# A change to a kernel

A Trainium2 kernel in Tile for eight cores. Each change is traced through the code before it is run; then its result is given, and at the end why.

## The inputs

From the reference program:

~~~python
D_MODEL = 1024
BATCH = 1
SEQ = 2048
DEPTH = 1
GRID_W = 64
CTX_LEN = 256
POOL_WIDTH = 512
POOL_WINDOWS = (2, 4, 8, 16)
POOL_GROUPS = len(POOL_WINDOWS)
POOL_GROUP_DIM = POOL_WIDTH // POOL_GROUPS
MLSTM_HEADS = 4
QK_HEAD_DIM = 64
V_HEAD_DIM = 128
QK_WIDTH = MLSTM_HEADS * QK_HEAD_DIM
MLSTM_WIDTH = MLSTM_HEADS * V_HEAD_DIM
N_GATES = 4 * MLSTM_HEADS
MIX_WIDTH = POOL_WIDTH + MLSTM_WIDTH
IN_WIDTH = POOL_WIDTH + 2 * QK_WIDTH + 2 * MLSTM_WIDTH + N_GATES
CONV_W = 3
CHUNK = 64
D_FF = -(-8 * D_MODEL // (3 * 256)) * 256
EPS = 1e-6
kernel_name = 'hybrid_pool_mlstm_dit_block'
_drawn_inputs = setup_float32
def setup_float32(seed: int = 0) -> dict:
    key = jax.random.key(0)
    ks = jax.random.split(key, 20)
    f32 = jnp.float32
    nrm = lambda k, shape, s: jax.random.normal(k, shape, f32) * s
    gate_i = nrm(ks[7], (DEPTH, 2 * MLSTM_HEADS), 0.1)
    gate_f = 3.0 + 3.0 * jax.random.uniform(ks[8], (DEPTH, 2 * MLSTM_HEADS), f32)
    return {
        'x': nrm(ks[0], (BATCH, SEQ, D_MODEL), 1.0),
        'c': nrm(ks[1], (BATCH, D_MODEL), 1.0),
        'ctx': nrm(ks[2], (BATCH, CTX_LEN, D_MODEL), 1.0),
        'c_ctx': nrm(ks[3], (D_MODEL,), 1.0),
        'w_ada': nrm(ks[4], (DEPTH, D_MODEL, 6 * D_MODEL), D_MODEL ** -0.5),
        'b_ada': nrm(ks[5], (DEPTH, 6 * D_MODEL), 0.02),
        'norm1': 1.0 + nrm(ks[6], (DEPTH, D_MODEL), 0.02),
        'w_in': nrm(ks[9], (DEPTH, D_MODEL, IN_WIDTH), D_MODEL ** -0.5),
        'conv_qk': nrm(ks[10], (DEPTH, CONV_W, 2 * QK_WIDTH), CONV_W ** -0.5),
        'gate_bias': jnp.concatenate([gate_i, gate_f], axis=-1),
        'pool_w': nrm(ks[11], (DEPTH, POOL_GROUPS, POOL_GROUP_DIM, POOL_GROUP_DIM), POOL_GROUP_DIM ** -0.5),
        'pool_scale': 1.0 + nrm(ks[12], (DEPTH, POOL_WIDTH), 0.02),
        'head_norm': 1.0 + nrm(ks[13], (DEPTH, MLSTM_WIDTH), 0.02),
        'w_out': nrm(ks[14], (DEPTH, MIX_WIDTH, D_MODEL), MIX_WIDTH ** -0.5),
        'norm2': 1.0 + nrm(ks[15], (DEPTH, D_MODEL), 0.02),
        'w_up': nrm(ks[16], (DEPTH, D_MODEL, 2 * D_FF), D_MODEL ** -0.5),
        'w_down': nrm(ks[17], (DEPTH, D_FF, D_MODEL), D_FF ** -0.5),
        'norm_f': 1.0 + nrm(ks[18], (D_MODEL,), 0.02),
    }
def setup_float32(seed=0):
    import zlib
    import numpy as np
    out = dict(_drawn_inputs(seed))
    spreads = {}
    factors = {'ctx': 22.919,
     'c_ctx': 11.539,
     'norm1': 5.38,
     'pool_scale': 6.681,
     'head_norm': 64.0,
     'norm2': 14.811,
     'norm_f': 8.294}
    for name, (base, spread) in spreads.items():
        noise = np.random.default_rng([zlib.crc32(name.encode()), seed]).standard_normal(out[name].shape)
        drawn = base * np.exp(spread * noise) if base else spread * noise
        out[name] = __import__('jax').numpy.asarray(drawn.astype(out[name].dtype))
    for name, factor in factors.items():
        out[name] = (out[name] * factor).astype(out[name].dtype)
    return out
def setup_inputs():
    return {k: jnp.asarray(v).astype(jnp.bfloat16) for k, v in setup_float32(0).items()}
~~~

## The kernel

This version passes the check below. Parts that the changes do not touch are left out, as marked.

~~~python
import numpy as np
import ml_dtypes
import concourse.bass as bass
from concourse import mybir
from concourse.libnrt import ArmIdentity, PhysicalAddress, get_dma_mask_from_physical
F32 = mybir.dt.float32
BF = mybir.dt.bfloat16
AF = mybir.ActivationFunctionType
OP = mybir.AluOpType
AX = mybir.AxisListType
GROUPS = [list(range(8))]
EPS = 1e-6
# ... lines 13 to 17 left out
def _const_bf():
# ... lines 19 to 22 left out
    mb = np.where(s >= t, 0.0, 1.0e30)
# ... lines 24 to 68 left out
def kernel(tc, ins, outs):
    nc = tc.nc
    x, c, ctx, c_ctx = ins["x"], ins["c"], ins["ctx"], ins["c_ctx"]
    out = outs[0]
    wada = ins["w_ada"]
    pid = nc.partition_id()
# ... lines 75 to 78 left out
    LN8 = float(np.log(8.0))
    pers = tc.tile_pool(name="pers", bufs=1)
    wk_pool = tc.tile_pool(name="work", bufs=3)
    ps = tc.tile_pool(name="ps", bufs=6, space=bass.MemoryType.PSUM)
    mopool = tc.tile_pool(name="mo", bufs=2, space=bass.MemoryType.PSUM)
    wpool = tc.tile_pool(name="wup", bufs=1)
    with pers as P, wk_pool as W, ps as PS, mopool as MO, wpool as WP, \
            tc.manual_schedule(engines={mybir.EngineType.PE, mybir.EngineType.Activation, mybir.EngineType.DVE,
                                     mybir.EngineType.Pool}):
        def bank(shape=(128, 512), dt=F32):
            return PS.tile(list(shape), dt, tag="bank", name="bank")
        def mobank(shape=(128, 512), dt=F32):
            return MO.tile(list(shape), dt, tag="mo", name="mo")
        def rstd(ss, n, w, bias):
            r = W.tile([128, 8], F32, name="rstd")
            nc.scalar.activation(r[:, 0:w], ss, AF.Ln, scale=1.0 / n, bias=bias)
            nc.scalar.activation(r[:, 0:w], r[:, 0:w], AF.Exp, scale=-0.5)
            return r
        early = tc.tile_pool(name="early", bufs=1)
        with early as E:
# ... lines 99 to 103 left out
            ident, mask_f, mask_b = cbf[:, 0:128], cbf[:, 128:256], cbf[:, 256:384]
            xt = P.tile([128, 2, 1024], BF, name="xt")
            xt_src = x[0, bass.ds(pid * 256, 256), :].rearrange("(t p) d -> p t d", p=128)
            for t in range(2):
# ... lines 108 to 120 stand in the diff
            r0 = 0
            for src, n in rsrc:
                nc.gpsimd.dma_start(rows[r0:r0 + n, :], src.rearrange("(a b) -> a b", b=128))
                r0 += n
            nc.gpsimd.dma_start(rows[72:84, :], ins["conv_qk"][0].rearrange("j (a b) -> (j a) b", b=128))
            tab = P.tile([128, 96], F32, name="tab")
            nc.sync.dma_start(tab[:], tab_d[bass.ds(pid * 128, 128), :])
            win_src = ins["w_in"][0].rearrange("(k p) f -> p k f", p=128)
            def load_cols(tile, c0, n, step):
                for a in range(0, 8, step):
                    nc.sync.dma_start(tile[:, a:a + step], win_src[:, a:a + step, c0:c0 + n])
            wg = E.tile([128, 8, 16], BF, name="wg")
# ... lines 133 to 143 stand in the diff
            nc.sync.dma_start(cf[:], cf_d[:, :])
            id32 = cf[:]
            wv = E.tile([128, 8, 512], BF, name="wv", tag="V")
            load_cols(wv, 1024, 512, 1)
# ... lines 148 to 151 left out
            wa2_src = wada[0, :, bass.ds(pid * 512 + 2048, 512)].rearrange("(k p) f -> p k f", p=128)
# ... lines 153 to 156 left out
            wq = E.tile([128, 8, 256], BF, name="wq", tag="Q")
            load_cols(wq, 512, 256, 2)
# ... lines 159 to 172 left out
            wup = []
# ... lines 174 to 182 left out
            wz = W.tile([128, 512], BF, name="to", bufs=2)
# ... lines 184 to 189 left out
            epst = P.tile([128, 1], F32, name="epst")
# ... lines 191 to 201 left out
            mb = [E.tile([64, 2, 256], F32, name=f"mb{s}") for s in range(2)]
            ends = [E.tile([64, 2], F32, name=f"ends{s}") for s in range(2)]
# ... lines 204 to 208 left out
            vxc = E.tile([128, 2, 129], BF, name="vxc")
# ... lines 210 to 240 left out
            nc.scalar.copy(m1s[:], m1[:].rearrange("p a b -> p (a b)"))
            m1all = E.tile([128, 8, 4], F32, name="m1all")
            with tc.collective(replica_groups=GROUPS, shared_outs=[m1all[:]], sems=1) as cc:
                (rs,) = cc.sems
                inc = cc.remote_dma_broadcast_einops(m1all[:], m1s[:], remote_sem=rs, repeat="R p f -> S p R f")
                cc.wait_inc(rs, inc, acquire=[m1all[:]])
            tr_tile(txs, xn, 1)
            rp = bank((128, 100), BF)
            nc.tensor.transpose(rp[:, 84:100], xh[:], ident[0:16, 0:16])
            nc.tensor.transpose(rp[:, 0:84], rows[:], ident[0:84, 0:84])
            jh = W.tile([16, 128], BF, name="jh", bufs=1)
            sh = E.tile([16, 3], F32, name="sh")
            nc.scalar.activation(jh[:], xh[:], AF.Square, accum_out=sh[:, 2:3])
            par = P.tile([128, 100], F32, name="par")
            nc.vector.tensor_copy(par[:], rp[:])
# ... lines 256 to 262 stand in the diff
            convh = P.tile([128, 12], F32, name="convh")
            nc.vector.tensor_scalar(convh[:], par[:, 72:84], 0.5, None, OP.mult)
            for ty in range(2):
# ... lines 266 to 271 left out
            nc.gpsimd.memset(vxc[:, :, 128:129], 1.0)
            nc.gpsimd.memset(ones_bf[:], 1.0)
            md1 = E.tile([128, 16, 2], F32, name="md1")
            nc.vector.tensor_tensor(md1[:], m1all[:].rearrange("p r (f v) -> p (r f) v", v=2),
                                    badaT[:, 0:16].unsqueeze(2).to_broadcast([128, 16, 2]), OP.add)
            A1 = E.tile([128, 8, 2], F32, name="A1")
            nc.vector.scalar_tensor_tensor(A1[:], md1[:, 8:16, :], 1.0, n1T.unsqueeze(2).to_broadcast([128, 8, 2]), OP.add, OP.mult)
            B1 = md1[:, 0:8, :]
            hx = E.tile([128, 8, 258], BF, name="hx")
            hc = E.tile([128, 8, 256], BF, name="hc")
            def evac_h(txs_, dst, off, v, ks=range(8)):
                for k in ks:
                    src = txs_[k // 4][:, k % 4].rearrange("p a b -> p (a b)")
                    if k >= 4:
                        nc.scalar.activation(dst[:, k, off:off + 256], src, AF.Identity,
                                             scale=A1[:, k, v:v + 1], bias=B1[:, k, v:v + 1])
                    else:
                        nc.vector.tensor_scalar(dst[:, k, off:off + 256], src,
                                                A1[:, k, v:v + 1], B1[:, k, v:v + 1], OP.mult, OP.add)
            evac_h(txs, hx, 1, 0)
            ssc = E.tile([128, 2], F32, name="ssc")
# ... lines 293 to 298 stand in the diff
            nc.vector.tensor_tensor(hh[:], hh[:], A1[:, :, 0:1].to_broadcast([128, 8, 2]), OP.mult)
# ... lines 300 to 307 stand in the diff
                G = mobank((128, 256))
                for i, k in enumerate((0, 4, 1, 5, 2, 6, 3, 7)):
                    nc.tensor.matmul(G[:], wgp[:, k, :], hx[:, k, 1:257] if s == 0 else hc[:, k, :],
# ... lines 311 to 313 left out
            def gate_lf(G):
                F = G[0:64, :]
                sp = W.tile([64, 256], F32, name="sp", bufs=1)
                lf = W.tile([64, 256], F32, name="lf", bufs=1)
                nc.scalar.activation(sp[:], F, AF.Abs)
                nc.scalar.activation(sp[:], sp[:], AF.Exp, scale=-1.0)
                nc.scalar.activation(sp[:], sp[:], AF.Ln, bias=1.0)
                nc.vector.scalar_tensor_tensor(lf[:], F, 0.0, sp[:], OP.min, OP.subtract)
                return lf
            def gate_scan(s, G, lf, between=lambda: None):
                m_ = mb[s]
                for p0 in (0, 32):
                    if p0:
                        between()
                    def od(v):
# ... lines 329 to 335 stand in the diff
                    nc.vector.tensor_copy(ends[s][p0:p0 + 4, :], m_[p0:p0 + 4, :, e])
                nul = W.tile([64, 1], F32, name="nul")
# ... lines 338 to 344 stand in the diff
                n = len(rows_)
                cps = bank((128, 2 * n, 64))
                for i, src in enumerate(rows_):
                    for tt in range(2):
                        nc.tensor.transpose(cps[:, 2 * i + tt, :], src[:, tt * 128:(tt + 1) * 128], id32)
                cols = E.tile([128, 2 * n, 2, 4], F32, name=name)
                nc.vector.tensor_copy(cols[:], cps[:].rearrange("p s (d e) -> p s d e", d=2)[:, :, :, 0:4])
                return cols[:].rearrange("p s d h -> p s (d h)")
            kT = E.tile([128, 2, 256], BF, name="kT")
            qT = E.tile([128, 2, 256], BF, name="qT")
            kcT = E.tile([128, 256], BF, name="kcT")
            def mm_qk(w, pr):
                pq = bank((128, 258))
                for k in range(8):
                    nc.tensor.matmul(pq[:], w[:, k, pr * 128:pr * 128 + 128], hx[:, k, :], start=(k == 0), stop=(k == 7))
                return pq
            def conv_mid(pq, w1, w, halo):
                t3 = W.tile([128, 256], F32, name="t3", bufs=2)
                nc.scalar.activation(t3[:], pq[:, 1:257] if halo else pq[:, 0:256], AF.Copy, scale=w1)
                return t3
            def conv_rest(t3, pq, w0, w2, halo):
                if halo:
                    nc.vector.scalar_tensor_tensor(t3[:], pq[:, 0:256], w0, t3[:], OP.mult, OP.add)
                    nc.vector.scalar_tensor_tensor(t3[:], pq[:, 2:258], w2, t3[:], OP.mult, OP.add)
                else:
                    nc.vector.scalar_tensor_tensor(t3[:, 1:256], pq[:, 0:255], w0, t3[:, 1:256], OP.mult, OP.add)
                    nc.vector.scalar_tensor_tensor(t3[:, 0:255], pq[:, 1:256], w2, t3[:, 0:255], OP.mult, OP.add)
            def cw(j, blk):
                return convh[:, j * 4 + blk:j * 4 + blk + 1]
            def conv_tanh(t3):
                tn = W.tile([128, 256], F32, name="tn", bufs=2)
                nc.scalar.activation(tn[:], t3[:], AF.Tanh)
                return tn
            def conv_end(dst, t3, tn):
                nc.vector.scalar_tensor_tensor(dst, tn[:], 1.0, t3[:], OP.add, OP.mult)
# ... lines 380 to 385 left out
            kwc = E.tile([128, 128], BF, name="kwc")
            def k_tr():
                kps = []
                for tt in range(2):
                    kp = bank((128, 2, 128), BF)
                    for pr in range(2):
                        nc.tensor.transpose(kp[:, pr, :], kT[:, pr, tt * 128:(tt + 1) * 128], ident)
                    kps.append(kp)
                return kps
            def scaled_k(kps, wc):
                for tt in range(2):
                    for d in range(2):
                        nc.vector.tensor_tensor(
                            kw[:, tt, d, :].rearrange("p (h e) -> p h e", h=4),
                            kps[tt][:].rearrange("p a (b e) -> p (a b) e", b=2),
                            wc[:, tt, d * 4:d * 4 + 4].unsqueeze(2).to_broadcast([128, 4, 64]), OP.mult)
            def state(dst):
                for pr in range(2):
                    st = bank((128, 2, 129))
                    for d in range(2):
                        for hp in range(2):
                            h = pr * 2 + hp
                            for tt in range(2):
                                nc.tensor.matmul(st[hp * 64:(hp + 1) * 64, d, :], kw[:, tt, d, h * 64:(h + 1) * 64],
                                                 vx[:, tt, h, :], start=(tt == 0), stop=(tt == 1))
                    if pr == 0:
                        nc.vector.tensor_copy(dst[:, 0:258], st[:].rearrange("p a b -> p (a b)"))
                    else:
                        nc.scalar.copy(dst[:, 258:516], st[:].rearrange("p a b -> p (a b)"))
            so = E.tile([128, 2, 512], BF, name="so")
            def o_gate(t):
                op_ = bank()
                for k in range(8):
                    nc.tensor.matmul(op_[:], lhs(t, k), wo[:, k, :], start=(k == 0), stop=(k == 7))
                return op_
            def o_tanh(t, op_):
                tn = W.tile([128, 512], BF, name="to", bufs=2)
                nc.scalar.activation(tn[:], op_[:], AF.Tanh, scale=0.5)
                nc.gpsimd.tensor_scalar(so[:, t], tn[:], 0.5, 0.5, OP.mult, OP.add)
# ... lines 425 to 431 stand in the diff
                    nc.vector.tensor_scalar(ct[:, t], ct[:, t], rc[:, t:t + 1], None, OP.mult)
            ux, nulx = gate_scan(0, Gx, lfx, ctx_scale)
            eall = E.tile([64, 8, 2], F32, name="eall")
            with tc.collective(replica_groups=GROUPS, shared_outs=[eall[:]], sems=1, stream="en") as cc:
                (rs,) = cc.sems
                inc = cc.remote_dma_broadcast_einops(eall[:], ends[0][:], remote_sem=rs, repeat="R p f -> S p R f")
                cc.wait_inc(rs, inc, acquire=[eall[:]])
            t3k = [conv_mid(pks[pr], cw(1, 2 + pr), None, True) for pr in range(2)]
            proj_v(0)
# ... lines 441 to 448 stand in the diff
            Gc = gates(1)
            lfc = gate_lf(Gc)
            nc.scalar.preload_act_table_set("exp_and_others")
            tnk = [conv_tanh(t3k[pr]) for pr in range(2)]
            m2 = bank((128, 4))
# ... lines 454 to 459 left out
            m2all = E.tile([128, 8, 4], F32, name="m2all")
            with tc.collective(replica_groups=GROUPS, shared_outs=[m2all[:]], sems=1, stream="m2") as cc:
                (rs,) = cc.sems
                inc = cc.remote_dma_broadcast_einops(m2all[:], m2s[:], remote_sem=rs, repeat="R p f -> S p R f")
# ... lines 464 to 547 stand in the diff
            def gate_diag(o0, hf):
                dg = W.tile([128, 4, 128], BF, name="dg", bufs=2)
                col = md2[:, o0 + hf * 4:o0 + hf * 4 + 4]
                nc.gpsimd.tensor_tensor(dg[:], ident.unsqueeze(1).to_broadcast([128, 4, 128]),
                                        col.unsqueeze(2).to_broadcast([128, 4, 128]), OP.mult)
                return dg
            def gate_row(dst, hf, dg):
                gp = bank()
                nc.tensor.matmul(gp[:], ones_bf[:], dg[:].rearrange("p a b -> p (a b)"), start=True, stop=True)
                nc.scalar.copy(dst[:, hf * 512:(hf + 1) * 512], gp[:])
            dgl = [gate_diag(0, hf) for hf in range(2)]
# ... lines 559 to 564 stand in the diff
            wjs = E.tile([128, 4, 9], F32, name="wjs")
            nc.scalar.copy(wjs[:], wps[:])
            dgs = E.tile([128, 4, 9, 128], BF, name="dgs", tag="A")
            def diag(i, eng):
                eng.tensor_tensor(dgs[:, i], ident.unsqueeze(1).to_broadcast([128, 9, 128]),
# ... lines 570 to 582 stand in the diff
            cst = E.tile([128, 129], BF, name="cst")
            nc.vector.tensor_copy(cst[:], stc[:])
            gcx = E.tile([128, 8, 129], BF, name="gcx")
            with tc.collective(replica_groups=GROUPS, shared_outs=[gcx[:]], sems=1, stream="cx") as cc:
# ... lines 587 to 593 stand in the diff
                rw = bank()
                for s in range(2):
                    nc.tensor.matmul(rw[:, s * 256:(s + 1) * 256], kT[hp * 64:hp * 64 + 64, pr, s * 128:(s + 1) * 128],
                                     qT[hp * 64:hp * 64 + 64, pr, :], start=True, stop=True)
                dl = []
                for d in range(2):
                    dps = bank((128, 384))
                    sel = ident[0:64, d * 32 + h:d * 32 + h + 1].to_broadcast([64, 128])
                    msk = mask_f if d == 0 else mask_b
                    spec = [(0, 0, 256, 0), (256, 128, 256, 256)] if d == 0 else [(0, 0, 128, 0), (128, 0, 256, 256)]
                    for c0, a, b, mc in spec:
                        nc.tensor.matmul(dps[:, c0:c0 + b - a], sel, Mr[:, a:b], start=True, stop=False)
                        nc.tensor.matmul(dps[:, mc:mc + 128], ident, msk, start=False, stop=True)
# ... lines 607 to 632 left out
            def pool_band(gi):
                dp = mobank((128, 256))
                for t in range(2):
                    nc.tensor.matmul(dp[:, t * 128:(t + 1) * 128], pu[:, t, gi * 128:(gi + 1) * 128],
                                     cbf[:, (3 + gi) * 128:(4 + gi) * 128], start=True, stop=True)
                ds_ = W.tile([128, 256], BF, name="ds_", bufs=2)
                nc.vector.tensor_copy(ds_[:], dp[:])
                return ds_
# ... lines 641 to 661 left out
            def att_out(t, h):
                pr = h // 2
                nl = bank((128, 2, 129))
# ... lines 665 to 668 left out
                for d in range(2):
                    for i, (s, c0) in enumerate(parts[d]):
                        nc.tensor.matmul(nl[:, d, :], Pts[:, h, d, c0:c0 + 128], vx[:, s, h, :], start=(i == 0), stop=False)
                    nc.tensor.matmul(nl[:, d, :], qs[:, pr * 2 + d, t * 128:(t + 1) * 128], C0p[:, h, d, :],
                                     start=False, stop=True)
                dv = nl[:, :, 128]
# ... lines 675 to 684 stand in the diff
                    nc.vector.scalar_tensor_tensor(hm[:, t, h], nls[h][:, 0, 0:128], den[:, t, 0, h:h + 1], hb[:], OP.mult, OP.add)
                for h in range(3):
                    j3 = W.tile([128, 128], F32, name="j3", bufs=2)
                    nc.scalar.activation(j3[:], hm[:, t, h], AF.Square, accum_out=ssq[:, t, h:h + 1])
                j3 = W.tile([128, 128], F32, name="j3", bufs=2)
                nc.vector.scalar_tensor_tensor(j3[:], hm[:, t, 3], 1.0, hm[:, t, 3], OP.mult, OP.mult, accum_out=ssq[:, t, 3:4])
                rhs_[t] = rstd(ssq[:, t], 128, 4, epst[:])
            def gate_out(t):
                rh = rhs_[t]
                for h in range(4):
                    nc.vector.scalar_tensor_tensor(hg[:, t, h * 128:(h + 1) * 128], hm[:, t, h], rh[:, h:h + 1],
                                                   so[:, t, h * 128:(h + 1) * 128], OP.mult, OP.mult)
            def mix_heads(t):
                tp = bank((128, 4, 128), BF)
                for h in range(4):
                    nc.tensor.transpose(tp[:, h, :], hg[:, t, h * 128:(h + 1) * 128], ident)
                for h in range(4):
                    nc.vector.tensor_scalar(mixT[:, 4 + h, t * 128:(t + 1) * 128], tp[:, h], hnT[:, h:h + 1], None, OP.mult)
            def out_mm(mo, t, hf, ks):
                for k in ks:
                    nc.tensor.matmul(mo[:], mixT[:, k, t * 128:(t + 1) * 128], wout[:, k, hf * 512:(hf + 1) * 512],
                                     start=False, stop=(k == 7))
            def res_mm(mo, t, hf):
                nc.tensor.matmul(mo[:], ident, xt[:, t, hf * 512:(hf + 1) * 512], start=True, stop=False)
# ... lines 709 to 713 left out
            a1 = att_mm(1)
            combine(0)
            att_p(1, *a1)
# ... lines 717 to 748 stand in the diff
            x2 = L.tile([128, 2, 1024], F32, name="x2")
            x2n = L.tile([128, 2, 1024], BF, name="x2n")
            s2 = L.tile([128, 2, 2], F32, name="s2")
            h2 = L.tile([128, 8, 256], BF, name="h2")
            def rstd2(pair):
                pe = W.tile([128, 1], F32, name="pe")
                nc.vector.tensor_scalar(pe[:], pair[:, 0:1], 1024 * EPS, None, OP.add)
                rr = W.tile([128, 1], F32, name="rr")
                nc.scalar.activation(rr[:], pair[:, 1:2], AF.Ln, bias=pe[:])
                nc.scalar.activation(rr[:], rr[:], AF.Exp, scale=-0.5)
                return rr
            def square(t, hf):
                j4 = W.tile([128, 512], BF, name="junk", bufs=2)
                nc.scalar.activation(j4[:], mos[t, hf][:], AF.Square, accum_out=s2[:, t, hf:hf + 1])
            def norm2(t):
                r2 = rstd2(s2[:, t])
                nc.vector.tensor_scalar(x2n[:, t, 0:512], mos[t, 0][:], r2[:], None, OP.mult)
# ... lines 766 to 784 left out
            j5 = W.tile([128, 512], BF, name="junk", bufs=2)
            nc.vector.tensor_copy(x2[:, 1, 0:512], mos[1, 0][:])
            nc.vector.scalar_tensor_tensor(j5[:], x2[:, 1, 0:512], 1.0, x2[:, 1, 0:512], OP.mult, OP.mult,
                                           accum_out=s2[:, 1, 0:1])
# ... lines 789 to 793 left out
            def up_mm(up, wt, i, c0, c1):
                for ga in range(2):
                    for j, k in enumerate((0, 4, 1, 5, 2, 6, 3, 7)):
                        nc.tensor.matmul(up[:, ga, c0:c1], wt[:, ga, k, i * 128:(i + 1) * 128], h2[:, k, c0:c1],
                                         start=(j == 0), stop=(j == 7))
            def up_act(up, b):
# ... lines 800 to 812 stand in the diff
            dgl = [gate_diag(24, hf) for hf in range(2)]
            nc.gpsimd.tensor_scalar(nf_bc[:], nf_bc[:], 32.0, None, OP.mult)
            for b0, nb, wt in wup:
# ... lines 816 to 822 stand in the diff
            nc.scalar.preload_act_table_set("natural_log_exp_and_others")
            wd = WP.tile([128, 22, 1024], BF, name="wd", offset=0)
# ... lines 825 to 830 left out
            for t in range(2):
                dns = []
                for hf in range(2):
                    dn_ = bank()
# ... lines 835 to 837 left out
                    tmp = L.tile([128, 512], F32, name="tmp", bufs=2)
# ... lines 839 to 841 left out
                    j4 = W.tile([128, 512], BF, name="junk", bufs=2)
# ... lines 843 to 850 left out
                with tc.collective(replica_groups=GROUPS, shared_outs=[og[t][:]], sems=2, stream=f"o{t}") as cc:
                    for arm in tc.SwitchCoreId([mybir.EngineType.Pool, mybir.EngineType.SP], n=128):
# ... lines 853 to 855 left out
                        for hf in range(2):
                            cc.remote_dma(og[t][:, r, hf * 512:hf * 512 + 512], ys[hf][:], remote_sem=cc.sems[hf],
                                          pid=pa.pnc, routing_id=pa.rid,
                                          dma_engine_mask=get_dma_mask_from_physical(arm.pa.phys, dst))
                        if r == 0:
                            tot = sum(get_dma_mask_from_physical(phys_of[arm.logical + q], dst).bit_count() for q in range(8))
                            for hf in range(2):
                                sl = slice(hf * 512, hf * 512 + 512)
                                cc.wait_inc(cc.sems[hf], tot, acquire=[og[t][:, :, sl]])
                                nc.sync.dma_start(ov[t][:, :, sl], og[t][:, :, sl])
~~~

## The check

Each version is built for the chip and then run in the instruction-level simulator with its race detector on. The run must end, and the outputs must be finite and agree with the reference within bounds. A version can fail by a data race, a semaphore race, a deadlock, NaN or inf, wrong values, a read of memory that it has not written, or a refusal by the build. The simulator fills memory that was never written with NaN and refuses most reads of bytes that still belong to an earlier tile. Tile gives a tile its slot at its first write; tiles of one tag take their slots in the order in which the code first writes them, while other ready work may be reordered; a deadlock over slots is found when the kernel is built.

## Change 1, to the kernel above

~~~diff
--- before.py
+++ after.py
@@ -108,13 +108,18 @@
                 nc.sync.dma_start(xt[:, t], xt_src[:, t])
             xh = E.tile([16, 128], BF, name="xh")
             for i, o in enumerate((2047, 256)):
-                nc.scalar.dma_start(xh[i * 8:i * 8 + 8, :],
+                nc.gpsimd.dma_start(xh[i * 8:i * 8 + 8, :],
                                     x[0, bass.ds((pid * 256 + o) % 2048, 1), :].rearrange("o (k f) -> (o k) f", f=128))
             nc.scalar.preload_act_table_set("natural_log_exp_and_others")
             wa1 = E.tile([128, 8, 256], BF, name="wa1", tag="D")
             wa1_src = wada[0, :, bass.ds(pid * 256, 256)].rearrange("(k p) f -> p k f", p=128)
             for a in range(0, 8, 4):
                 nc.sync.dma_start(wa1[:, a:a + 4], wa1_src[:, a:a + 4])
+            ct = E.tile([128, 2, 1024], BF, name="ct", tag="C")
+            ct_src = ctx[0].rearrange("(t p) d -> p t d", p=128)
+            for t in range(2):
+                for hf in range(2):
+                    nc.sync.dma_start(ct[:, t, hf * 512:(hf + 1) * 512], ct_src[:, t, hf * 512:(hf + 1) * 512])
             rows = E.tile([84, 128], BF, name="rows")
             rsrc = [(ins["norm1"][0], 8), (ins["norm2"][0], 8), (ins["b_ada"][0], 48),
                     (ins["head_norm"][0], 4), (ins["pool_scale"][0], 4)]
@@ -133,11 +138,6 @@
             load_cols(wg, 2048, 16, 8)
             gbr = E.tile([1, 16], BF, name="gbr")
             nc.sync.dma_start(gbr[:], ins["gate_bias"][:, :])
-            ct = E.tile([128, 2, 1024], BF, name="ct", tag="C")
-            ct_src = ctx[0].rearrange("(t p) d -> p t d", p=128)
-            for t in range(2):
-                for hf in range(2):
-                    nc.sync.dma_start(ct[:, t, hf * 512:(hf + 1) * 512], ct_src[:, t, hf * 512:(hf + 1) * 512])
             wkk = E.tile([128, 8, 256], BF, name="wkk", tag="K")
             load_cols(wkk, 768, 256, 2)
             cf = P.tile([64, 64], F32, name="cf")
@@ -256,7 +256,6 @@
             nc.vector.tensor_scalar(sh[:, 0:2], tab[0:16, 93:95], sh[:, 2:3], None, OP.mult)
             shp = mobank((128, 2))
             nc.tensor.matmul(shp[:], one16[:], sh[:, 0:2], start=True, stop=True)
-            rh_ = rstd(shp[:], 1024, 2, epst[:])
             warm(4)
             n1T, n2T, badaT = par[:, 0:8], par[:, 8:16], par[:, 16:64]
             hnT, pscT = par[:, 64:68], par[:, 68:72]
@@ -293,6 +292,7 @@
             def ctx_stat(t):
                 j3 = W.tile([128, 1024], BF, name="junk", bufs=2)
                 nc.scalar.activation(j3[:], ct[:, t], AF.Square, accum_out=ssc[:, t:t + 1])
+            rh_ = rstd(shp[:], 1024, 2, epst[:])
             hh = W.tile([128, 8, 2], F32, name="hh")
             nc.vector.tensor_tensor(hh[:], par[:, 84:100].rearrange("p (r k) -> p k r", r=2),
                                     rh_[:, 0:2].unsqueeze(1).to_broadcast([128, 8, 2]), OP.mult)
@@ -300,8 +300,9 @@
             nc.vector.tensor_tensor(hh[:], hh[:], B1[:, :, 0:1].to_broadcast([128, 8, 2]), OP.add)
             nc.vector.tensor_scalar(hx[:, :, 0], hh[:, :, 0], tab[:, 81:82], None, OP.mult)
             nc.vector.tensor_scalar(hx[:, :, 257], hh[:, :, 1], tab[:, 82:83], None, OP.mult)
-            j3 = W.tile([128, 1024], BF, name="junk", bufs=2)
-            nc.vector.scalar_tensor_tensor(j3[:], ct[:, 0], 1.0, ct[:, 0], OP.mult, OP.mult, accum_out=ssc[:, 0:1])
+            for t in range(2):
+                j3 = W.tile([128, 1024], BF, name="junk", bufs=2)
+                nc.vector.scalar_tensor_tensor(j3[:], ct[:, t], 1.0, ct[:, t], OP.mult, OP.mult, accum_out=ssc[:, t:t + 1])
             def lhs(t, k):
                 return hx[:, k, 1 + t * 128:129 + t * 128]
             def gates(s):
@@ -329,7 +330,7 @@
                         return v if p0 == 0 else v[:, ::-1]
                     nc.vector.tensor_tensor_scan(od(m_[p0:p0 + 4, 1, :]), od(lf[p0:p0 + 4, :]), zr[p0:p0 + 4, :], 0.0, OP.add, OP.add)
                     nc.vector.tensor_tensor_scan(od(m_[p0:p0 + 4, 0, :]), od(lf[p0:p0 + 4, :]), od(G[64 + p0:68 + p0, :]), NEG, OP.add, OP.max)
-                u = E.tile([64, 256], F32, name="u0") if s == 0 else W.tile([64, 256], F32, name="Ux", bufs=1)
+                u = E.tile([64, 256], F32, name="u0") if s == 0 else E.tile([64, 256], F32, name="u1")
                 nc.vector.tensor_tensor(u[:], G[64:128, :], m_[:, 1, :], OP.subtract)
                 for p0 in (0, 32):
                     e = 255 if p0 == 0 else 0
@@ -338,7 +339,7 @@
                 nc.vector.tensor_tensor(nul[:], ends[s][:, 1:2], ends[s][:, 0:1], OP.subtract)
                 return u, nul
             def gate_w(s, u, nul):
-                wkr = E.tile([64, 256], F32, name=f"wkr{s}", tag="wkr")
+                wkr = E.tile([64, 256], F32, name=f"wkr{s}")
                 nc.scalar.activation(wkr[:], u[:], AF.Exp, bias=nul[:])
                 return wkr
             def to_cols(name, *rows_):
@@ -425,7 +426,6 @@
             Gx = gates(0)
             lfx = gate_lf(Gx)
             pks = [mm_qk(wkk, pr) for pr in range(2)]
-            nc.scalar.activation(j3[:], ct[:, 1], AF.Square, accum_out=ssc[:, 1:2])
             rc = rstd(ssc[:], 1024, 2, epst[:])
             def ctx_scale():
                 for t in range(2):
@@ -441,8 +441,8 @@
             tcs = tr_banks()
             for t in range(2):
                 tr_tile(tcs, ct, t)
+            evac_h(tcs, hc, 0, 1)
             wkx = gate_w(0, ux, nulx)
-            evac_h(tcs, hc, 0, 1)
             proj_v(1)
             for pr in range(2):
                 conv_rest(t3k[pr], pks[pr], cw(0, 2 + pr), cw(2, 2 + pr), True)
@@ -464,84 +464,12 @@
                 cc.wait_inc(rs, inc, acquire=[m2all[:]])
             op0 = o_gate(0)
             o_tanh(0, op0)
-            prr, ttr = pid // 4, pid % 2
-            pkc = bank((128, 256))
-            for k in range(8):
-                nc.tensor.matmul(pkc[:], wkk[:, k, bass.ds(prr * 128, 128)], hc[:, k, :], start=(k == 0), stop=(k == 7))
-            vcp = bank((128, 256))
-            for k in range(8):
-                nc.tensor.matmul(vcp[:], hc[:, k, bass.ds(ttr * 128, 128)], wv[:, k, bass.ds(prr * 256, 256)],
-                                 start=(k == 0), stop=(k == 7))
-            uc, nulc = gate_scan(1, Gc, lfc)
-            for pr in range(2):
-                conv_end(kT[:, pr], t3k[pr], tnk[pr])
-            wkcr = gate_w(1, uc, nulc)
-            cwc = E.tile([128, 3], F32, name="cwc")
-            cvw = convh[:].rearrange("p (j b) -> p j b", b=4)
-            nc.vector.tensor_scalar(cwc[:], cvw[:, :, 2], tab[:, 83:84], None, OP.mult)
-            nc.vector.scalar_tensor_tensor(cwc[:], cvw[:, :, 3], tab[:, 84:85], cwc[:], OP.mult, OP.add)
-            t3c = conv_mid(pkc, cwc[:, 1:2], None, False)
-            nc.scalar.copy(vxc[:, :, 0:128], vcp[:].rearrange("p (h v) -> p h v", h=2))
-            ab = E.tile([64, 9, 8], F32, name="ab")
-            nc.vector.tensor_tensor(ab[:], tab[0:64, 0:72].rearrange("p (j l) -> p j l", l=8),
-                                    eall[:, :, 1].unsqueeze(1).to_broadcast([64, 9, 8]), OP.mult)
-            ej = E.tile([64, 9], F32, name="ej")
-            nc.vector.tensor_reduce(ej[:], ab[:], AX.X, OP.add)
-            nc.vector.tensor_tensor(ej[:, 0:8], ej[:, 0:8], eall[:, :, 0], OP.add)
-            nc.vector.tensor_tensor(ej[:, 8:9], ej[:, 8:9], ends[1][:, 0:1], OP.add)
-            nc.vector.tensor_tensor(ej[:], ej[:], tab[0:64, 72:81], OP.add)
-            m0 = E.tile([64, 3], F32, name="m0")
-            nc.vector.tensor_reduce(m0[:, 0:1], ej[:], AX.X, OP.max)
-            nc.vector.tensor_scalar(m0[:, 1:2], m0[:, 0:1], -1.0, None, OP.mult)
-            nc.vector.tensor_scalar(m0[:, 2:3], m0[:, 0:1], -LN8, None, OP.add)
-            conv_rest(t3c, pkc, cwc[:, 0:1], cwc[:, 2:3], False)
-            Ux = W.tile([64, 256], F32, name="Ux", bufs=1)
-            nc.vector.tensor_tensor(Ux[:], mb[0][:, 0, :], mb[0][:, 1, :], OP.subtract)
-            Mr = E.tile([64, 256], BF, name="Mr")
-            nc.vector.tensor_scalar(Mr[:], Ux[:], m0[:, 0:1], None, OP.max)
-            flr = E.tile([64, 256], F32, name="flr")
-            nc.vector.scalar_tensor_tensor(flr[:], mb[0][:, 1, :], -1.0, Mr[:], OP.mult, OP.subtract)
-            wj = E.tile([64, 9], BF, name="wj")
-            nc.scalar.activation(wj[:], ej[:], AF.Exp, bias=m0[:, 1:2])
-            wir = E.tile([64, 256], BF, name="wir")
-            nc.scalar.activation(wir[:], Mr[:], AF.Exp, scale=-1.0, bias=m0[:, 2:3])
-            tnc = conv_tanh(t3c)
-            conv_end(kcT[:], t3c, tnc)
-            pqs = [mm_qk(wq, pr) for pr in range(2)]
-            t3q = [conv_mid(pqs[pr], cw(1, pr), None, True) for pr in range(2)]
-            wkc = to_cols("wkc", wkx)
-            kps = k_tr()
-            scaled_k(kps, wkc)
-            op1 = o_gate(1)
-            pay = E.tile([128, 516], BF, name="pay")
-            state(pay)
-            gall = E.tile([128, 8, 516], BF, name="gall", tag="B")
-            with tc.collective(replica_groups=GROUPS, shared_outs=[gall[:]], sems=1, stream="st") as cc:
-                (rs,) = cc.sems
-                inc = cc.remote_dma_broadcast_einops(gall[:], pay[:], remote_sem=rs, repeat="R p f -> S p R f")
-                cc.wait_inc(rs, inc, acquire=[gall[:]])
-            for pr in range(2):
-                conv_rest(t3q[pr], pqs[pr], cw(0, pr), cw(2, pr), True)
-            tnq = [conv_tanh(t3q[pr]) for pr in range(2)]
-            o_tanh(1, op1)
-            nc.scalar.preload_act_table_set("natural_log_exp_and_others")
-            for pr in range(2):
-                conv_end(qT[:, pr], t3q[pr], tnq[pr])
-            wkcc = to_cols("wkcc", wkcr)
-            kcp = bank((128, 128), BF)
-            nc.tensor.transpose(kcp[:], kcT[:, bass.ds(ttr * 128, 128)], ident)
-            wsel = E.tile([128, 8, 2], F32, name="wsel")
-            nc.vector.tensor_tensor(wsel[:], wkcc.rearrange("p s (g e) -> p (s g) e", e=2),
-                                    tab[:, 85:93].unsqueeze(2).to_broadcast([128, 8, 2]), OP.mult)
-            wcs = E.tile([128, 2], F32, name="wcs")
-            nc.vector.tensor_reduce(wcs[:], wsel[:].rearrange("p g e -> p e g"), AX.X, OP.add)
-            nc.vector.tensor_tensor(kwc[:].rearrange("p (h e) -> p h e", h=2), kcp[:].rearrange("p (h e) -> p h e", h=2),
-                                    wcs[:].unsqueeze(2).to_broadcast([128, 2, 64]), OP.mult)
             md2 = P.tile([128, 32], F32, name="md2")
-            nc.vector.tensor_tensor(md2[:], m2all[:].rearrange("p r f -> p (r f)"), badaT[:, 16:48], OP.add)
+            nc.gpsimd.tensor_tensor(md2[:], m2all[:].rearrange("p r f -> p (r f)"), badaT[:, 16:48], OP.add)
             A2 = P.tile([128, 8], F32, name="A2")
-            nc.vector.scalar_tensor_tensor(A2[:], md2[:, 16:24], 1.0, n2T, OP.add, OP.mult)
-            nc.vector.tensor_scalar(A2[:], A2[:], 32.0, None, OP.mult)
+            nc.gpsimd.tensor_scalar(A2[:], md2[:, 16:24], 1.0, None, OP.add)
+            nc.gpsimd.tensor_tensor(A2[:], A2[:], n2T, OP.mult)
+            nc.gpsimd.tensor_scalar(A2[:], A2[:], 32.0, None, OP.mult)
             B2 = md2[:, 8:16]
             g1b = P.tile([128, 1024], F32, name="g1b")
             g2b = P.tile([128, 1024], F32, name="g2b")
@@ -559,6 +487,77 @@
             def fold(ks):
                 for k in ks:
                     nc.gpsimd.tensor_tensor(wout[:, k], wout[:, k], g1b[:], OP.mult)
+            cwc = E.tile([128, 3], F32, name="cwc")
+            cvw = convh[:].rearrange("p (j b) -> p j b", b=4)
+            nc.gpsimd.tensor_scalar(cwc[:], cvw[:, :, 2], tab[:, 83:84], None, OP.mult)
+            c3 = E.tile([128, 3], F32, name="c3")
+            nc.gpsimd.tensor_scalar(c3[:], cvw[:, :, 3], tab[:, 84:85], None, OP.mult)
+            nc.gpsimd.tensor_tensor(cwc[:], cwc[:], c3[:], OP.add)
+            Ux = W.tile([64, 256], F32, name="Ux", bufs=1)
+            nc.gpsimd.tensor_tensor(Ux[:], mb[0][:, 0, :], mb[0][:, 1, :], OP.subtract)
+            prr, ttr = pid // 4, pid % 2
+            pkc = bank((128, 256))
+            for k in range(8):
+                nc.tensor.matmul(pkc[:], wkk[:, k, bass.ds(prr * 128, 128)], hc[:, k, :], start=(k == 0), stop=(k == 7))
+            vcp = bank((128, 256))
+            for k in range(8):
+                nc.tensor.matmul(vcp[:], hc[:, k, bass.ds(ttr * 128, 128)], wv[:, k, bass.ds(prr * 256, 256)],
+                                 start=(k == 0), stop=(k == 7))
+            uc, nulc = gate_scan(1, Gc, lfc)
+            pqs = [mm_qk(wq, pr) for pr in range(2)]
+            wkc = to_cols("wkc", wkx)
+            for pr in range(2):
+                conv_end(kT[:, pr], t3k[pr], tnk[pr])
+            kps = k_tr()
+            ab = E.tile([64, 9, 8], F32, name="ab")
+            nc.vector.tensor_tensor(ab[:], tab[0:64, 0:72].rearrange("p (j l) -> p j l", l=8),
+                                    eall[:, :, 1].unsqueeze(1).to_broadcast([64, 9, 8]), OP.mult)
+            ej = E.tile([64, 9], F32, name="ej")
+            nc.vector.tensor_reduce(ej[:], ab[:], AX.X, OP.add)
+            nc.vector.tensor_tensor(ej[:, 0:8], ej[:, 0:8], eall[:, :, 0], OP.add)
+            nc.vector.tensor_tensor(ej[:, 8:9], ej[:, 8:9], ends[1][:, 0:1], OP.add)
+            nc.vector.tensor_tensor(ej[:], ej[:], tab[0:64, 72:81], OP.add)
+            m0 = E.tile([64, 3], F32, name="m0")
+            nc.vector.tensor_reduce(m0[:, 0:1], ej[:], AX.X, OP.max)
+            nc.vector.tensor_scalar(m0[:, 1:2], m0[:, 0:1], -1.0, None, OP.mult)
+            nc.vector.tensor_scalar(m0[:, 2:3], m0[:, 0:1], -LN8, None, OP.add)
+            wj = E.tile([64, 9], BF, name="wj")
+            nc.scalar.activation(wj[:], ej[:], AF.Exp, bias=m0[:, 1:2])
+            t3c = E.tile([128, 256], F32, name="t3c", tag="wkr0")
+            nc.scalar.activation(t3c[:], pkc[:], AF.Copy, scale=cwc[:, 1:2])
+            nc.scalar.copy(vxc[:, :, 0:128], vcp[:].rearrange("p (h v) -> p h v", h=2))
+            wkcr = gate_w(1, uc, nulc)
+            Mr = E.tile([64, 256], BF, name="Mr")
+            nc.vector.tensor_scalar(Mr[:], Ux[:], m0[:, 0:1], None, OP.max)
+            wir = E.tile([64, 256], BF, name="wir")
+            nc.scalar.activation(wir[:], Mr[:], AF.Exp, scale=-1.0, bias=m0[:, 2:3])
+            t3q = [conv_mid(pqs[pr], cw(1, pr), None, True) for pr in range(2)]
+            for hf in range(2):
+                gate_row(g1b, hf, dgl[hf])
+            fold(range(1))
+            conv_rest(t3c, pkc, cwc[:, 0:1], cwc[:, 2:3], False)
+            tnc = conv_tanh(t3c)
+            for pr in range(2):
+                conv_rest(t3q[pr], pqs[pr], cw(0, pr), cw(2, pr), True)
+                if pr == 0:
+                    conv_end(kcT[:], t3c, tnc)
+            tnq = [conv_tanh(t3q[pr]) for pr in range(2)]
+            op1 = o_gate(1)
+            wkcc = to_cols("wkcc", wkcr)
+            kcp = bank((128, 128), BF)
+            nc.tensor.transpose(kcp[:], kcT[:, bass.ds(ttr * 128, 128)], ident)
+            for pr in range(2):
+                conv_end(qT[:, pr], t3q[pr], tnq[pr])
+            scaled_k(kps, wkc)
+            o_tanh(1, op1)
+            nc.scalar.preload_act_table_set("natural_log_exp_and_others")
+            flr = E.tile([64, 256], F32, name="flr", tag="u1")
+            nc.vector.scalar_tensor_tensor(flr[:], mb[0][:, 1, :], -1.0, Mr[:], OP.mult, OP.subtract)
+            uf = to_cols("uf", ux, flr)
+            u8 = E.tile([128, 2, 8], F32, name="u8")
+            nc.vector.tensor_scalar(u8[:], uf[:, 0:2], -LN8, None, OP.add)
+            flo = E.tile([128, 2, 8], F32, name="flo")
+            nc.scalar.activation(flo[:], uf[:, 2:4], AF.Exp)
             wps = bank((128, 4, 9))
             for i in range(4):
                 nc.tensor.matmul(wps[:, i, :], selq[:, i, :], wj[:], start=True, stop=True)
@@ -570,13 +569,20 @@
                                   wjs[:, i].unsqueeze(2).to_broadcast([128, 9, 128]), OP.mult)
             for i in range(2):
                 diag(i, nc.gpsimd)
-            uf = to_cols("uf", ux, flr)
-            u8 = E.tile([128, 2, 8], F32, name="u8")
-            nc.vector.tensor_scalar(u8[:], uf[:, 0:2], -LN8, None, OP.add)
-            flo = E.tile([128, 2, 8], F32, name="flo")
-            nc.scalar.activation(flo[:], uf[:, 2:4], AF.Exp)
-            for hf in range(2):
-                gate_row(g1b, hf, dgl[hf])
+            pay = E.tile([128, 516], BF, name="pay")
+            state(pay)
+            gall = E.tile([128, 8, 516], BF, name="gall", tag="B")
+            with tc.collective(replica_groups=GROUPS, shared_outs=[gall[:]], sems=1, stream="st") as cc:
+                (rs,) = cc.sems
+                inc = cc.remote_dma_broadcast_einops(gall[:], pay[:], remote_sem=rs, repeat="R p f -> S p R f")
+                cc.wait_inc(rs, inc, acquire=[gall[:]])
+            wsel = E.tile([128, 8, 2], F32, name="wsel")
+            nc.vector.tensor_tensor(wsel[:], wkcc.rearrange("p s (g e) -> p (s g) e", e=2),
+                                    tab[:, 85:93].unsqueeze(2).to_broadcast([128, 8, 2]), OP.mult)
+            wcs = E.tile([128, 2], F32, name="wcs")
+            nc.vector.tensor_reduce(wcs[:], wsel[:].rearrange("p g e -> p e g"), AX.X, OP.add)
+            nc.vector.tensor_tensor(kwc[:].rearrange("p (h e) -> p h e", h=2), kcp[:].rearrange("p (h e) -> p h e", h=2),
+                                    wcs[:].unsqueeze(2).to_broadcast([128, 2, 64]), OP.mult)
             stc = bank((128, 129))
             for hp in range(2):
                 nc.tensor.matmul(stc[hp * 64:hp * 64 + 64, :], kwc[:, hp * 64:hp * 64 + 64], vxc[:, hp, :], start=True, stop=True)
@@ -587,7 +593,7 @@
                 (rs,) = cc.sems
                 inc = cc.remote_dma_broadcast_einops(gcx[:], cst[:], remote_sem=rs, repeat="R p f -> S p R f")
                 cc.wait_inc(rs, inc, acquire=[gcx[:]])
-            fold(range(5))
+            fold(range(1, 5))
             Pts = E.tile([128, 4, 2, 384], BF, name="Pts", tag="V")
             def att_mm(h):
                 pr, hp = h // 2, h % 2
@@ -675,10 +681,11 @@
                 nc.scalar.activation(den[:, t, :, h], dv, AF.Abs)
                 return nl
             rhs_ = {}
-            def normalise(t, nls):
+            def normalise(t, nls, between=lambda: None):
                 dt_ = den[:, t].rearrange("p d h -> p (d h)")
                 nc.vector.tensor_tensor(dt_, dt_, flo[:, t], OP.max)
                 nc.vector.reciprocal(dt_, dt_)
+                between()
                 for h in range(4):
                     hb = W.tile([128, 128], F32, name="hb", bufs=4)
                     nc.scalar.activation(hb[:], nls[h][:, 1, 0:128], AF.Copy, scale=den[:, t, 1, h:h + 1])
@@ -717,32 +724,34 @@
             pool_in(1)
             a2 = att_mm(2)
             fold(range(5, 8))
+            dss = [pool_band(gi) for gi in range(2)]
             att_p(2, *a2)
-            dss = [pool_band(gi) for gi in range(2)]
             combine(1)
             a3 = att_mm(3)
             for gi in range(2):
                 pool_out(gi, dss[gi])
+            dss += [pool_band(gi) for gi in range(2, 4)]
             att_p(3, *a3)
-            dss += [pool_band(gi) for gi in range(2, 4)]
-            nl0 = [att_out(0, h) for h in range(4)]
             for gi in range(2, 4):
                 pool_out(gi, dss[gi])
+            mos = {}
+            def mix_pool(t, hf):
+                mos[t, hf] = bank() if t else mobank()
+                res_mm(mos[t, hf], t, hf)
+                out_mm(mos[t, hf], t, hf, range(4))
+            nl0 = [att_out(0, h) for h in range(4)]
             normalise(0, nl0)
+            mix_pool(0, 0)
             nl1 = [att_out(1, h) for h in range(4)]
-            normalise(1, nl1)
-            gate_out(0)
+            normalise(1, nl1, lambda: gate_out(0))
+            mix_pool(0, 1)
+            mix_heads(0)
             gate_out(1)
-            mos = {}
-            for t in range(2):
-                for hf in range(2):
-                    mos[t, hf] = bank() if t else mobank()
-                    res_mm(mos[t, hf], t, hf)
-                    out_mm(mos[t, hf], t, hf, range(4))
-            for t in range(2):
-                mix_heads(t)
+            mix_pool(1, 0)
             for hf in range(2):
                 out_mm(mos[0, hf], 0, hf, range(4, 8))
+            mix_heads(1)
+            mix_pool(1, 1)
         with tc.tile_pool(name="late", bufs=1, reuse_waits="tile") as L, tc.tile_pool(name="wup2", bufs=1, reuse_waits="tile") as WQ:
             for i in range(3, 6):
                 load_up(WQ, *up_chunks[i], (i - 3) * 16384)
@@ -800,13 +809,14 @@
                 sg = W.tile([128, 256], BF, name="sg")
                 nc.scalar.activation(sg[:], up[:, 0, :], AF.Silu)
                 nc.vector.tensor_tensor(act[:, b, :], up[:, 1, :], sg[:], OP.mult)
-            ups = [bank((128, 2, 256)) for _ in range(2)] + [mobank((128, 2, 256))]
+            ups = [bank((128, 2, 256)) for _ in range(2)] + [mobank((128, 2, 256)) for _ in range(2)]
             for i in range(2):
                 up_mm(ups[i], wup[0][2], i, 0, 128)
             h2_tr(1)
-            up_mm(ups[2], wup[0][2], 2, 0, 128)
+            for i in range(2, 4):
+                up_mm(ups[i], wup[0][2], i, 0, 128)
             nc.scalar.preload_act_table_set("silu_and_others")
-            for i in range(3):
+            for i in range(4):
                 up_mm(ups[i], wup[0][2], i, 128, 256)
                 up_act(ups[i], i)
             keep(1)
@@ -816,7 +826,7 @@
                 if b0 == 4:
                     for hf in range(2):
                         gate_row(g2b, hf, dgl[hf])
-                for i in range(3 if b0 == 0 else 0, nb):
+                for i in range(nb if b0 else 0):
                     up = bank((128, 2, 256))
                     up_mm(up, wt, i, 0, 256)
                     up_act(up, b0 + i)
~~~

### Trace

1. The hunks in order.
 - `xh` loads move to the gpsimd queue, and `ct` loads move earlier.
 - `rh_ = rstd(shp[:], ...)` moves below `evac_h`; it touches a "mo" bank.
 - Both `ssc` columns go to DVE.
 - `u` for s=1 becomes E tile `u1`, and `wkr` splits into `wkr0` and `wkr1`.
 - `evac_h(tcs, hc, 0, 1)` precedes `gate_w(0)`.
 - The middle section is reordered: `md2`, `A2`, `cwc` and `Ux` go to Pool, `t3c` takes tag "wkr0", `flr` takes tag "u1", and the "bank" order changes.
 - `fold` is split 0, 1–4.
 - `normalise` gains `between`; pool bands, `mix_pool` and `mix_heads` interleave.
 - `ups` has four tiles, two of them "mo".

2. Inputs. `xh` is read only after its two gpsimd DMAs, which write rows 0–7 and 8–15, all 16. `ct` keeps its tile and tag "C"; only its issue place changes. A plain DMA is legal from the gpsimd queue.

3. Does the later `rh_` starve the "mo" tag of two slots? `shp` now lives until an ACT `Ln` after `evac_h`. The next visible claimant is `G = mobank(...)` in `gates(0)`, later in program order on every engine. The `Ln` needs only `shp` and `epst`. `warm(4)` and the `for ty` body are left out, so their banks cannot be counted. First reader of `rh_` is the `hh` product, on the line after its new place.

4. Is `ssc` complete before `rc`? The loop writes `ssc[:, 0:1]` at t=0 and `ssc[:, 1:2]` at t=1 before `rc = rstd(ssc[:], ...)`. The removed ACT square was the only other writer of column 1. "junk" has two slots, and both trips are on DVE.

5. Shared E tags. `t3c` on "wkr0" takes 256 fp32 = 1024 bytes per partition, as `wkr0` does. The last reader of `wkr0` is `to_cols("wkc", wkx)`, whose PE transposes precede the ACT write of `t3c`; those transposes need nothing from `t3c`. `flr` on "u1": the last reader of `u1` is `gate_w(1, uc, nulc)` on ACT, and `flr` is written on DVE later. `u0` stays until `to_cols("uf", ux, flr)` under its own name. Space: `wkr` gains 1024 bytes, `u1` replaces `flr`'s own kilobyte, and `c3` is 12 bytes; growth is about 1 KiB, and the total cannot be formed.

6. Pool operands. `md2` reads `m2all` and `badaT`, a slice of SBUF `par`; `A2` reads `md2` and `n2T`; `cwc` and `c3` read `convh` and `tab`; `Ux` reads `mb[0]`. All are SBUF, so the Trainium skill's ban on GpSimd touching PSUM (PSUM page) is met. The algebra is kept: (md2+1)·n2T·32, and cvw2·tab83 + cvw3·tab84. The dependent Pool instructions get their waits from Tile, and the operands are partition-aligned. `mb[0]` was read whole before as well; the fill of its unscanned rows is in left-out lines.

7. "bank", six slots, under the strictest reading, rotation. Order: pkc 1, vcp 2, pq0 3, pq1 4, wkc cps 5, kps0 6, then kps1 1, gp0 2, gp1 3, op1 4, wkcc 5, kcp 6, uf 1, wps 2, st 3 and 4, stc 5, the next one 6. Does kps1 lock? It needs `pkc` freed by DVE `conv_rest(t3c, pkc, ...)`. Before that DVE does the scan, the wkc copy, `conv_end(kT)`, the `ej` chain and `Mr`; none reads `kps`. `t3c` on ACT follows `wj`, which needs `m0` only. It frees.

8. gp0 needs `vcp`, freed by the ACT copy into `vxc`. gp1 needs pq0: its readers are `conv_mid` on ACT, before the gate_row copies, and `conv_rest(t3q[0], ...)` on DVE. DVE then meets `conv_end(kcT[:], t3c, tnc)` under `if pr == 0`, and `tnc` stands on ACT behind the gp1 copy. Is that a cycle? No: pq0's `conv_rest` comes before that `conv_end`, so gp1 is written, copied, and `tnc` follows. op1 needs pq1, freed by the pr=1 `conv_rest` after it.

9. kcp on slot 6 needs both halves of kps0 read in `scaled_k`. DVE before it: the wkcc copy, whose transposes precede kcp on PE, and `conv_end(qT)`, whose `tnq` waits for no later PE work. It frees. uf on slot 1 needs kps1, the same `scaled_k`. st 4 needs `o_tanh(1, op1)`, earlier on ACT. The next one, on 6, needs the `kwc` product, which precedes `stc`. If slots are taken from any free one, the waits are weaker.

10. The work tags. "t3" has two slots: `t3k` is released by `conv_end(kT)` on DVE before ACT reaches `t3q`'s need. "tn": `tnk0`, `tnk1`, then `tnc` on slot 0, `tnq0` on slot 1, `tnq1` on slot 0 after `conv_end(kcT)`; that needs only `tnc`. "dg" holds the two `dgl` until the `gate_row` pair.

11. Activation tables. `wj`, `wkcr`, `wir` and the tanh calls run under exp_and_others; the ScalarE page of the Trainium skill lists exp and tanh in it. `o_tanh(1, op1)` precedes the preload of natural_log_exp_and_others, and `flo` needs only exp after it.

12. `fold(range(1))` follows both `gate_row(g1b, ...)`, so all 1024 columns of `g1b` exist. The rows folded are 0, 1–4, 5–7: each once, before `mix_pool` multiplies.

13. Tail of the attention. `ds_` has two slots: bands 0 and 1 are read by `pool_out` before bands 2 and 3 are written. `nl0` takes four banks; `nl1` takes two more and then waits for `normalise(0)`, which precedes it on ACT and DVE. `gate_out(0)` inside `normalise(1)` reads `rhs_[0]` set in `normalise(0)`. `mix_heads(0)` needs only that. `out_mm(mos[0, hf], 0, hf, range(4, 8))` follows `mix_heads(0)`. `mix_heads(1)` follows `gate_out(1)`. The four `mos` stand in separate banks, each opened by `res_mm` with `start=True`, so no group clears another.

14. `ups`: the fourth tile takes the second "mo" slot, which `mos[0, 1]` held. Its readers stand in `norm2` and left-out lines; the printed span from `ups =` to `keep(1)` contains no `keep(0)`, so t=0's visible uses come earlier. The first chunk has four blocks, since the next has `b0 == 4`; blocks 0–3 are computed by halves 0–127 and 128–255, and `range(nb if b0 else 0)` skips them. No block is missed.

15. Weighing. No printed line gives a fault. The riskiest new access is gp1 taking pq0's bank while `tnc` waits behind it, closed by the order of `conv_rest` before `conv_end` within trip pr=0. Next is the second "mo" bank in `ups`, which rests partly on left-out readers. The forecast is a pass.

Verdict before the run: it passes the check (chance of passing: 79 in 100).

### Result

The version passed the check.

## Why change 1 passed

A near version deadlocked:

~~~text
concourse.bass_interp.DeadlockException: Deadlock detected!
Tile Ux_665 (needed by I-666, InstTensorTensor from kernel.py::334) is waiting for a slot of tag 'Ux' (without tag= or offset=, a tile's tag is its name) of pool 'work' (bufs=1); all of that tag's slots are held by Ux_641.
Tile wd_1869 (needed by I-1870, InstDMACopy from kernel.py::835) is waiting for a slot of tag 'offset=0 bytes=45056 bufs=1 align_bytes=32' of pool 'wup' (bufs=1); live tiles on the bytes of that tag's free slots: wup0_226, wup4_243, wup8_260.
If the tiles on a line above must be live at the same time, raise bufs= for their tag or give some of them another tag.
[cut]
~~~

From that version to this one:

~~~diff
--- before.py
+++ after.py
@@ -331,5 +331,5 @@
                     nc.vector.tensor_tensor_scan(od(m_[p0:p0 + 4, 1, :]), od(lf[p0:p0 + 4, :]), zr[p0:p0 + 4, :], 0.0, OP.add, OP.add)
                     nc.vector.tensor_tensor_scan(od(m_[p0:p0 + 4, 0, :]), od(lf[p0:p0 + 4, :]), od(G[64 + p0:68 + p0, :]), NEG, OP.add, OP.max)
-                u = E.tile([64, 256], F32, name="u0") if s == 0 else W.tile([64, 256], F32, name="Ux", bufs=1)
+                u = E.tile([64, 256], F32, name="u0") if s == 0 else E.tile([64, 256], F32, name="u1")
                 nc.vector.tensor_tensor(u[:], G[64:128, :], m_[:, 1, :], OP.subtract)
                 for p0 in (0, 32):
@@ -524,5 +524,6 @@
             wj = E.tile([64, 9], BF, name="wj")
             nc.scalar.activation(wj[:], ej[:], AF.Exp, bias=m0[:, 1:2])
-            t3c = conv_mid(pkc, cwc[:, 1:2], None, False)
+            t3c = E.tile([128, 256], F32, name="t3c", tag="wkr0")
+            nc.scalar.activation(t3c[:], pkc[:], AF.Copy, scale=cwc[:, 1:2])
             nc.scalar.copy(vxc[:, :, 0:128], vcp[:].rearrange("p (h v) -> p h v", h=2))
             wkcr = gate_w(1, uc, nulc)
@@ -539,7 +540,8 @@
             for pr in range(2):
                 conv_rest(t3q[pr], pqs[pr], cw(0, pr), cw(2, pr), True)
+                if pr == 0:
+                    conv_end(kcT[:], t3c, tnc)
             tnq = [conv_tanh(t3q[pr]) for pr in range(2)]
             op1 = o_gate(1)
-            conv_end(kcT[:], t3c, tnc)
             wkcc = to_cols("wkcc", wkcr)
             kcp = bank((128, 128), BF)
@@ -550,5 +552,5 @@
             o_tanh(1, op1)
             nc.scalar.preload_act_table_set("natural_log_exp_and_others")
-            flr = E.tile([64, 256], F32, name="flr")
+            flr = E.tile([64, 256], F32, name="flr", tag="u1")
             nc.vector.scalar_tensor_tensor(flr[:], mb[0][:, 1, :], -1.0, Mr[:], OP.mult, OP.subtract)
             uf = to_cols("uf", ux, flr)
~~~

The easiest break was the one-slot "Ux" tag. The change moves the write of `Ux = W.tile(..., name="Ux", bufs=1)` from DVE to Pool and ahead of `gate_scan(1, Gc, lfc)`. Its only printed reader is the DVE `Mr` operation. `Mr` needs `m0`, hence `ends[1]`, which the same `gate_scan` writes after `u`.

In the near version `u` for s=1 was also a "Ux" tile. DVE therefore stopped at `u` while the `Mr` that would free the slot stood behind it. The message names this pair: Ux_665, needed by I-666, waits while Ux_641 holds the slot. The `wd_1869` line is likely a follow-on.

`E.tile([64, 256], F32, name="u1")` removes the shared slot. Before the change `uc` came first, and `gate_w(1, uc, nulc)` on ACT freed it for `Ux`.

A second cycle, not run, stood behind it. Two-slot "t3" held `t3k`, then `t3c`, `t3q[0]`, `t3q[1]`. `t3q[1]` needs `t3c` released by `conv_end(kcT[:], t3c, tnc)`, but that followed `conv_rest(t3q[1], ...)` on DVE, and `tnc` followed `t3q` on ACT. `tag="wkr0"` takes `t3c` out of it.

The rule, from the message and the code: a tile waits for its tag's slot, and on an engine listed in `tc.manual_schedule` the in-order stream must not hold the releasing reader behind it.

On a chip. No chip run of this version is shown, and a pass in the simulator leaves that open.

The trace in hindsight. The forecast was right, but the deciding risk was not tested. Step 5 places `u1` and `t3c` under their new tags and closes their reuse correctly; no step asks about the "Ux" slot, and step 10 goes through the work tags "t3", "tn" and "dg" without it. Step 15 ranks the gp1 bank as riskiest; that path does close.

One slip: step 7, "follows `wj`, which needs `m0` only": `wj` reads `ej` and `m0`, both on DVE earlier, so the conclusion holds. A smaller one is in step 3: the `hh` product does not stand on the line after `rh_`, since `hh = W.tile(...)` stands between them; nothing turns on it. The bank rotation recounts correctly from pkc on slot 1 to stc on 5.

Steps 3, 13 and 14 rest partly on left-out lines (`warm`, `pool_out`, `norm2`'s rest); the pass settles those doubts.

To carry over. When a reorder moves a one-slot tile's first write ahead of another tile of its tag, check that the first tile's last reader does not stand behind the second's first write on the same engine. Repeat this for two-slot tags that gain an overlapping user.
